# A change to a kernel

A Trainium2 kernel in raw Bass. Each change is traced through the code before it is run; then its result is given, and at the end why.

## The inputs

From the reference program:

~~~python
D_MODEL = 1024
BATCH = 1
SEQ = 512
DEPTH = 1
GRID_W = 64
Q_BLOCK = 128
ROPE_THETA = 10000.0
EPS = 1e-6
H_A = 8
QK_NOPE = 64
QK_ROPE = 32
V_DIM_A = 64
Q_LORA = 256
KV_LORA = 128
H_B = 8
KV_B = 2
HD_B = 64
D_FF = 4 * D_MODEL
PLE_DIM = 256
IN_SPLITS = [Q_LORA, KV_LORA + QK_ROPE, H_B * HD_B, KV_B * HD_B, KV_B * HD_B, D_MODEL, D_MODEL]
D_IN = sum(IN_SPLITS)
DEPTH_2 = 2
N_A_LAYERS = DEPTH_2 // 2
N_B_LAYERS = DEPTH_2 - N_A_LAYERS
GDN_HEADS = 8
GDN_DK = 128
GDN_DV = 128
GDN_QK_WIDTH = GDN_HEADS * GDN_DK
GDN_V_WIDTH = GDN_HEADS * GDN_DV
GDN_CONV = 4
GDN_CHUNK = 64
GDN_IN_WIDTH = 2 * GDN_QK_WIDTH + 2 * GDN_V_WIDTH + 2 * GDN_HEADS
FOX_HEADS = 16
FOX_HD = 64
FOX_WIDTH = FOX_HEADS * FOX_HD
FOX_QBLOCK = 128
KV_WIDTH = 2 * FOX_WIDTH + FOX_HEADS
D_FF_2 = int(math.ceil(8 * D_MODEL / 3 / 256) * 256)
RMS_EPS = 1e-6
_drawn_inputs = setup_inputs
def setup_inputs(seed=0):
    out = dict(first_inputs(seed))
    for name, value in second_inputs(seed + 1).items():
        if name != "x":
            out[name + "_2"] = value
    return out
def setup_inputs(seed=0):
    import zlib
    import numpy as np
    out = dict(_drawn_inputs(seed))
    spreads = {}
    factors = {'g_mix': 4.895, 'g_qa': 8.0, 'g_kva': 5.612, 'g_qn': 8.0, 'g_kn': 8.0, 'g_ple': 25.83}
    for name, (base, spread) in spreads.items():
        noise = np.random.default_rng([zlib.crc32(name.encode()), seed]).standard_normal(out[name].shape)
        drawn = base * np.exp(spread * noise) if base else spread * noise
        out[name] = __import__('jax').numpy.asarray(drawn.astype(out[name].dtype))
    for name, factor in factors.items():
        out[name] = (out[name] * factor).astype(out[name].dtype)
    return out
~~~

## The kernel

This version passes the check below. Parts that the changes do not touch are left out, as marked.

~~~python
import math
import numpy as np
P = 128
T = 512
TT = T // P
D = 1024
DT = D // P
EPS = 1e-6
GRID_W = 64
ROPE_THETA = 10000.0
HEADS = 8
NOPE, ROPE, DV_A = 64, 32, 64
# ... lines 13 to 27 left out
SOLVE = 32
# ... lines 29 to 88 left out
class Stage:
# ... lines 90 to 93 left out
    def sem(self, name):
        s = self.stack.enter_context(self.nc.semaphore(f"{self.label}_{name}"))
        self.sems.append(s)
        return s
# ... lines 98 to 129 left out
        self.products = enter(nc.semaphore("products_done"))
# ... lines 131 to 136 left out
        self.total = n
        self.width, self.tiles_before, tiles = [], [0], 0
        for _, segments in plan:
# ... lines 140 to 302 left out
def build_program(nc, w, plan, constants, tables, out):
# ... lines 304 to 320 left out
    with ctx:
        weights = Weights(nc, enter, plan, w["weights"])
# ... lines 323 to 327 left out
        psum = enter(nc.psum_tensor("psum", [P, 8, T], f32))
# ... lines 329 to 358 left out
        def front(gates, split, q_a, k_a, v_a, qk_b, v_b):
# ... lines 360 to 379 left out
            with stage("front", 152) as s:
# ... lines 381 to 391 left out
                swapped, scaled, turned_scaled, in_place = [s.sem(n) for n in ("swapped", "scaled", "turned_scaled", "in_place")]
# ... lines 393 to 399 left out
                with nc.Block() as block:
                    @block.sync
                    def _(sp):
                        weights.load(sp, 0)
                        sp.dma_start(gains[:], w["gains"]).then_inc(gains_in, 16)
                        for n in range(4):
                            sp.dma_start(x[:, 2 * n:2 * n + 2, :], w["x"][:, 2 * n:2 * n + 2, :]).then_inc(x_in[n], 16)
                        sp.dma_start(const[:], constants[:, 0:N_SMALL_CONST]).then_inc(const_in, 16)
                        weights.load(sp, 1)
                        sp.dma_start(table[:], tables.rearrange("n p t -> p n t")).then_inc(table_in, 16)
                        sp.dma_start(conv[:], w["conv"]).then_inc(conv_in, 16)
                        weights.load_for(sp, "mixer_in")
                        weights.load_for(sp, "latent_up")
                        weights.load_for(sp, "gates")
                    @block.tensor
                    def _(pe):
# ... lines 416 to 520 left out
                    def _(act):
# ... lines 522 to 574 left out
                    def _(pool):
                        pool.wait_ge(weights.products, weights.tiles_before[latent_chunk + 1])
                        pool.wait_ge(in_place, 1)
                        for h in range(HEADS):
                            nc.gpsimd.tensor_copy(k_a[NOPE:DQ_A, h, :], k_pe[NOPE:DQ_A, :])
                        for h in range(HEADS):
                            tile, buffer, _, _ = jobs[1 + h // 4]
                            rows = slice(h % 4 * ROPE, (h % 4 + 1) * ROPE)
                            if h % 4 == 0:
                                pool.wait_ge(scaled, 2 + h // 4)
                                pool.wait_ge(turned_scaled, 2 + h // 4)
                            nc.gpsimd.tensor_tensor(out=q_a[NOPE:DQ_A, h, :], in0=tile[rows], in1=buffer[rows], op=ALU.add)
                    @block.vector
                    def _(dve):
# ... lines 589 to 698 left out
        def attention(label, pairs, out_split, forget=False, prob=None, decayed=None, at=None):
# ... lines 700 to 702 left out
            with stage(label, at) as s:
# ... lines 704 to 722 left out
                with nc.Block() as block:
                    @block.tensor
                    def _(pe):
# ... lines 726 to 775 left out
                    def _(dve):
                        def maximum(step):
                            if step >= len(steps):
                                return
                            pair, qt = steps[step]
                            n = keys(qt)
                            for head in range(2):
                                u = 2 * step + head
                                dve.wait_ge(scored, u + 1)
                                if forget:
                                    if u == 0:
                                        pair.wait_decay(dve)
                                    if u >= 4:
                                        dve.wait_ge(exp_ready, u - 3)
                                    nc.vector.tensor_tensor_reduce(
                                        out=decayed[:, u % 4, 0:n], in0=psum[:, u % 4, 0:n], in1=pair.decay(head, n), scale=-1.0,
                                        scalar=3.0e38, op0=ALU.add, op1=ALU.min, accum_out=small[:, 0, u:u + 1]).then_inc(max_ready, 1)
                                else:
                                    nc.vector.tensor_reduce(small[:, 0, u:u + 1], psum[:, u % 4, 0:n], AX.X, ALU.max,
                                                            negate=True).then_inc(max_ready, 1)
                        def finish(step):
                            pair, qt = steps[step]
                            if qt == last_of_pair:
                                dve.wait_ge(high_ready, step // TT + 1)
                                nc.vector.tensor_tensor(out=out_split[:, 1, pair.out, :], in0=psum[:, result_bank(step), :],
                                                        in1=out_split[:, 0, pair.out, :].bitcast(f32),
                                                        op=ALU.subtract).then_inc(stored, 1)
                        maximum(0)
                        maximum(1)
                        for step in range(len(steps)):
                            dve.wait_ge(exp_ready, 2 * step + 2)
                            nc.vector.reciprocal(small[:, 2, 2 * step:2 * step + 2],
                                                 small[:, 1, 2 * step:2 * step + 2]).then_inc(inverted, 1)
                            n = keys(steps[step][1])
                            dve.wait_ge(inverted, step + 1)
                            for u in (2 * step, 2 * step + 1):
                                nc.vector.tensor_scalar(prob_tiles[:, u % 6, 0:n], prob_tiles[:, u % 6, 0:n], small[:, 2, u:u + 1], None,
                                                        ALU.mult).then_inc(normed, 1)
                            maximum(step + 2)
                            if step >= 2:
                                finish(step - 2)
                        finish(len(steps) - 1)
                    @block.scalar
                    def _(act):
                        if forget:
                            nc.scalar.copy(identity_16[:], identity).then_inc(bias_ready, 1)
                            nc.scalar.copy(bias_16[:], constant("causal_bias")).then_inc(bias_ready, 1)
                        def exponent(step):
                            if step >= len(steps):
                                return
                            pair, qt = steps[step]
                            n = keys(qt)
                            for head in range(2):
                                u = 2 * step + head
                                act.wait_ge(max_ready, u + 1)
                                if u >= 6:
                                    act.wait_ge(turned, u - 5)
                                source = decayed[:, u % 4, 0:n] if forget else psum[:, u % 4, 0:n]
                                nc.scalar.activation(prob_tiles[:, u % 6, 0:n], source, ACT.Exp, bias=small[:, 0, u:u + 1],
                                                     scale=-1.0 if forget else 1.0,
                                                     accum_out=small[:, 1, u:u + 1]).then_inc(exp_ready, 1)
                        def finish(step):
                            pair, qt = steps[step]
                            if qt == last_of_pair:
                                act.wait_ge(attended, step + 1)
                                nc.scalar.copy(out_split[:, 0, pair.out, :], psum[:, result_bank(step), :]).then_inc(high_ready, 1)
                        exponent(0)
                        for step in range(len(steps)):
                            exponent(step + 1)
                            if step >= 2:
                                finish(step - 2)
                            n = keys(steps[step][1])
                            for u in (2 * step, 2 * step + 1):
                                act.wait_ge(turned, u + 1)
                                if step >= 3:
                                    act.wait_ge(attended, step - 2)
                                nc.scalar.copy(prob_t[:, u % 6, 0:n], psum[:, 4 + u % 2, 0:n]).then_inc(turned_act, 1)
                        finish(len(steps) - 1)
# ... lines 854 to 1071 left out
        class Mlp:
# ... lines 1073 to 1091 left out
            def tensor(self, pe):
# ... lines 1093 to 1121 left out
                pe.wait_ge(self.before.added, 6)
# ... lines 1123 to 1134 left out
            def scalar(self, act):
                weights.split_high(act, Chunk(self.start + 2))
                for half in range(2):
                    for i in range(self.half_tiles):
# ... lines 1139 to 1142 left out
                        if n >= 2:
                            act.wait_ge(self.squared, n - 1)
                        nc.scalar.activation(self.relu[:, i % 2, :], psum[:, self.bank_of(half, i), :], ACT.Relu).then_inc(self.rectified, 1)
                        act.wait_ge(self.squared, n + 1)
# ... lines 1147 to 1154 left out
                for m in range(DT):
                    act.wait_ge(self.added, DT + m + 1)
# ... lines 1157 to 1162 left out
            def vector(self, dve):
                def scale(half, m):
                    n = DT * half + m
                    dve.wait_ge(weights.products, weights.tiles_before[self.down_chunk(half, self.half_chunks - 1)] + m + 1)
                    if n >= 2:
                        dve.wait_ge(self.added, n - 1)
                    nc.vector.tensor_tensor(out=self.scaled[:, m % 2, :], in0=psum[:, self.out_bank[m], :], in1=self.entry.factor[:],
                                            op=ALU.mult).then_inc(self.read, 1)
                def add(half, m):
                    dve.wait_ge(self.read, DT * half + m + 1)
                    nc.vector.tensor_tensor(out=x[:, m, :], in0=self.scaled[:, m % 2, :], in1=x[:, m, :],
                                            op=ALU.add).then_inc(self.added, 1)
# ... lines 1175 to 1177 left out
                for half in range(2):
                    for i in range(self.half_tiles):
# ... lines 1180 to 1183 left out
                        nc.vector.tensor_tensor(out=self.square[:, i % 2, :], in0=self.relu[:, i % 2, :], in1=self.relu[:, i % 2, :],
                                                op=ALU.mult).then_inc(self.squared, 1)
# ... lines 1186 to 1211 left out
        class Embedding:
            def __init__(self, s, p_tiles, p_split, kept):
                self.p_tiles, self.p_split, self.kept, self.start = p_tiles, p_split, kept, weights.start["ple"]
                self.p_in, self.high_ready, self.low_ready, self.read = [s.sem(f"p_{n}") for n in ("in", "high_ready", "low_ready", "read")]
# ... lines 1216 to 1239 left out
        class PleGate:
            def __init__(self, s, entry, embedding, following, rings):
# ... lines 1242 to 1245 left out
                self.read, self.tanh_ready, self.gated_ready, self.added = [
                    s.sem(f"ple_{n}") for n in ("read", "tanh_ready", "gated_ready", "added")]
# ... lines 1248 to 1267 left out
            def scalar(self, act):
# ... lines 1269 to 1274 left out
                for t in range(DT + 1):
# ... lines 1276 to 1280 left out
                    if 1 <= t < DT:
                        act.wait_ge(self.added, t)
# ... lines 1283 to 1286 left out
                act.wait_ge(self.added, DT)
                self.following.square(act, DT - 1)
                self.following.first_high(act, DT - 1)
            def vector(self, dve):
# ... lines 1291 to 1294 left out
                for t in range(DT + 2):
# ... lines 1296 to 1303 left out
                    if 1 <= t <= DT:
                        dve.wait_ge(self.tanh_ready, t)
                        if t >= 3:
                            dve.wait_ge(self.added, t - 2)
# ... lines 1308 to 1311 left out
                        nc.vector.tensor_tensor(out=x[:, t - 1, :], in0=x[:, t - 1, :], in1=self.gated[:, (t - 1) % 2, :],
                                                op=ALU.add).then_inc(self.added, 1)
# ... lines 1314 to 1318 left out
        class FinalEntry:
            sum_bank, factor_bank, residual_bank = 6, 7, 6
            def __init__(self, s, first_split, split, scratch, residual_factor):
# ... lines 1322 to 1326 left out
                (self.gains_ready, self.first_high_done, self.first_low_done, self.squared, self.gain_squared, self.accumulated,
                 self.gain_accumulated, self.summed, self.steps, self.rooted, self.inverted, self.spread, self.factor_ready,
                 self.residual_spread, self.residual_ready, self.scaled, self.high_done, self.low_done) = [s.sem(f"final_{n}") for n in (
# ... lines 1330 to 1348 left out
            def square(self, act, t):
# ... lines 1350 to 1352 left out
                nc.scalar.activation(square_sum[:] if t == 0 else self.squares[:, t % 2, :], x[:, t, :], ACT.Square).then_inc(self.squared, 1)
                nc.scalar.activation(self.gain_sum if t == 0 else self.gain_squares[:, t % 2, :], x[:, t, :], ACT.Square,
                                     scale=gain("g_final", t)).then_inc(self.gain_squared, 1)
            def accumulate(self, dve, t):
                if t == 0:
                    return
                dve.wait_ge(self.squared, t + 1)
# ... lines 1360 to 1377 left out
            def factors(self, dve):
                mean, inverse, ratio, under_root, inverted = (self.stat[:, 0, :], self.stat[:, 2, :], self.stat[:, 3, :],
                                                              self.stat[:, 0:2, :], self.stat[:, 6:8, :])
                dve.wait_ge(self.summed, 1)
                nc.vector.tensor_scalar(mean, psum[:, self.sum_bank, 0:TT], 1.0 / D, EPS, ALU.mult, ALU.add).then_inc(self.steps, 1)
                dve.wait_ge(self.steps, 1)
                nc.vector.reciprocal(inverse, mean).then_inc(self.steps, 1)
# ... lines 1385 to 1390 left out
                dve.wait_ge(self.rooted, 1)
                nc.vector.reciprocal(inverted, self.stat[:, 4:6, :]).then_inc(self.inverted, 1)
            def roots(self, act):
                act.wait_ge(self.steps, 4)
                nc.scalar.activation(self.stat[:, 4:6, :], self.stat[:, 0:2, :], ACT.Sqrt).then_inc(self.rooted, 1)
            def spread_factors(self, pe):
                pe.wait_ge(self.inverted, 1)
# ... lines 1398 to 1412 left out
            def high(self, act, t):
                act.wait_ge(self.scaled, t + 1)
                nc.scalar.copy(self.split[:, 0, t, :], self.ring[:, t % 4, :]).then_inc(self.high_done, 1)
            def operand(self, dve):
                dve.wait_ge(self.factor_ready, 1)
                for t in range(DT + 1):
                    if t < DT:
                        nc.vector.scalar_tensor_tensor(out=self.ring[:, t % 4, :], in0=x[:, t, :], scalar=self.gains[:, t:t + 1],
                                                       in1=self.factor, op0=ALU.mult, op1=ALU.mult).then_inc(self.scaled, 1)
# ... lines 1422 to 1430 left out
        class Closing:
            def __init__(self, s, prefix, gain_after, out_bank, last_tiles, ring, factor, following,
                         next_chunk, next_squares, floor=None):
# ... lines 1434 to 1438 left out
                (self.squared, self.accumulated, self.saved, self.summed, self.mean, self.root, self.inverted) = [
                    s.sem(f"{prefix}_{n}") for n in (
                        "squared", "accumulated", "saved", "result_summed", "result_mean", "result_root", "result_inverted")]
                (self.spread, self.factor_copied, self.scaled_ready) = [
                    s.sem(f"{prefix}_{n}") for n in ("result_spread", "factor_copied", "scaled_ready")]
                self.added, self.next_squared, self.next_summed, self.part_summed, self.part_mean = [
                    s.sem(f"{prefix}_{n}") for n in ("added", "next_squared", "next_summed", "part_summed", "part_mean")]
            def tensor(self, pe):
# ... lines 1447 to 1452 left out
                pe.wait_ge(self.squared, DT)
# ... lines 1454 to 1457 left out
                pe.wait_ge(self.inverted, 1)
# ... lines 1459 to 1463 left out
            def load_roots(self, act):
                nc.scalar.activation(self.stat[:, 3, 0:1], ones, ACT.Sqrt)
            def square(self, act, m):
                act.wait_ge(weights.products, self.last_tiles + m + 1)
# ... lines 1468 to 1470 left out
                nc.scalar.activation(target, psum[:, self.out_bank[m], :], ACT.Square).then_inc(self.squared, 1)
# ... lines 1472 to 1474 left out
            def scalar(self, act):
                act.wait_ge(self.mean, 1)
                nc.scalar.activation(self.stat[:, 1, :], self.stat[:, 0, :], ACT.Sqrt).then_inc(self.root, 1)
                act.wait_ge(self.scaled_ready, 1)
                nc.scalar.copy(self.factor[:], psum[:, self.out_bank[1], :]).then_inc(self.factor_copied, 1)
                for m in range(DT):
                    act.wait_ge(self.added, m + 1)
# ... lines 1482 to 1484 left out
            def accumulate(self, dve, m):
                dve.wait_ge(self.squared, m + 1)
# ... lines 1487 to 1490 left out
            def factors(self, dve):
# ... lines 1492 to 1494 left out
                if self.floor is None:
                    nc.vector.tensor_scalar(stat[:, 0, :], part, 1.0 / D, EPS, ALU.mult, ALU.add).then_inc(self.part_mean, 1)
                else:
                    nc.vector.scalar_tensor_tensor(out=stat[:, 0, :], in0=part, scalar=1.0 / D, in1=self.floor,
# ... lines 1499 to 1501 left out
                nc.vector.scalar_tensor_tensor(out=stat[:, 0, :], in0=psum[:, self.out_bank[1], 0:TT], scalar=1.0 / D, in1=stat[:, 0, :],
                                               op0=ALU.mult, op1=ALU.add).then_inc(self.mean, 1)
                dve.wait_ge(self.root, 1)
                nc.vector.reciprocal(stat[:, 2, :], stat[:, 1, :]).then_inc(self.inverted, 1)
            def scale(self, dve, m):
                target = self.scaled[:, m % 4, :]
# ... lines 1508 to 1519 left out
            def add(self, dve, m, added):
                dve.wait_ge(self.scaled_ready, m + 1)
                nc.vector.tensor_tensor(out=x[:, m, :], in0=x[:, m, :], in1=self.scaled[:, m % 4, :], op=ALU.add).then_inc(added, 1)
            def vector(self, dve):
                self.factors(dve)
                for m in range(DT):
                    self.scale(dve, m)
                    if m >= 2:
                        self.entry.low(dve, m - 2)
                    self.add(dve, m, self.added)
                for m in (DT - 2, DT - 1):
                    self.entry.low(dve, m)
                for m in range(1, DT):
                    dve.wait_ge(self.next_squared, m + 1)
                    if m >= 2:
                        dve.wait_ge(self.next_summed, m - 1)
                    nc.vector.tensor_tensor(out=square_sum[:], in0=square_sum[:], in1=self.next_squares[:, m, :],
                                            op=ALU.add).then_inc(self.next_summed, 1)
        class TokenClosing:
            def __init__(self, s, banks, last_tiles, floor, turned_x, end_gain, results, junk):
# ... lines 1540 to 1549 stand in the diff
                for m in range(DT):
                    last = nc.tensor.transpose(psum[:, 6 + m // 4, m % 4 * P:(m % 4 + 1) * P], x[:, m, j * P:(j + 1) * P], identity)
                last.then_inc(self.x_turned, 1)
            def keep_x(self, act, j):
                act.wait_ge(self.x_turned, j + 1)
                nc.scalar.copy(self.turned_x[:, j, :].rearrange("p (b c) -> p b c", b=2), psum[:, 6:8, :]).then_inc(self.x_kept, 1)
            def load_gain(self, sp, tiles):
                sp.wait_ge(weights.products, tiles)
                sp.dma_start(self.end_gain[:], w["end_gain"]).then_inc(self.gain_in, 16)
# ... lines 1559 to 1565 stand in the diff
                nc.scalar.activation(self.stat[:, 4, 0:1], ones, ACT.Sqrt)
# ... lines 1567 to 1573 stand in the diff
                        act.wait_ge(weights.products, self.last_tiles + n + 1)
                        if n >= 2:
                            act.wait_ge(self.squared, n - 1)
                        nc.scalar.activation(self.junk[:, half, :], psum[:, self.banks[n], :], ACT.Square,
                                             accum_out=self.stat[:, 0, n:n + 1]).then_inc(self.squared, 1)
# ... lines 1579 to 1615 stand in the diff
                self.split, self.closing, self.before, self.chunks = split, closing, before, DT // 2
            def sync(self, sp):
                weights.load_for(sp, self.label)
            def tensor(self, pe):
                start, split, before, out_bank = self.start, self.split, self.before, self.closing.out_bank
                def free(bank):
                    if before is not None:
                        before.wait_bank(pe, bank)
                    return bank
                pe.wait_ge(weights.low_ready, start + 1)
                high, low = weights.parts(Chunk(start), DT)
                for k in range(DT):
                    if before is not None:
                        before.wait_tile(pe, k)
                    for m in range(2):
                        sl = slice(m * P, (m + 1) * P)
                        last = product(psum[:, free(out_bank[m]) if k == 0 else out_bank[m], :], (high[:, k, sl], low[:, k, sl]),
                                       (split[:, 0, k, :], split[:, 1, k, :]), k == 0, k == DT - 1)
# ... lines 1634 to 1639 left out
                self.closing.tensor(pe)
            def scalar(self, act):
                weights.split_high(act, Chunk(self.start + 1))
                self.closing.load_roots(act)
                for c in range(self.chunks):
                    self.closing.square(act, 2 * c)
                    self.closing.square(act, 2 * c + 1)
                    if c + 2 <= self.chunks:
                        weights.split_high(act, Chunk(self.start + c + 2))
                    if c + 2 == self.chunks:
                        weights.split_high(act, Chunk(self.closing.next_chunk))
                self.closing.scalar(act)
            def vector(self, dve):
                weights.split_low_vector(dve, self.start + 1)
                for c in range(self.chunks):
                    for m in (2 * c, 2 * c + 1):
                        if 1 <= m < DT - 1:
                            self.closing.accumulate(dve, m)
                    if c + 2 <= self.chunks:
                        weights.split_low_vector(dve, self.start + c + 2)
                    if c + 2 == self.chunks:
                        weights.split_low_vector(dve, self.closing.next_chunk)
                self.closing.vector(dve)
        class GatedFeedForward:
            def __init__(self, s, label, entry, before, closing, hidden, ring):
                self.label, self.start, self.entry, self.before, self.closing = label, weights.start[label], entry, before, closing
                self.f_tiles, self.down_chunks = D_FF2 // P, D_FF2 // 256
                self.hidden, self.by_tokens = hidden, isinstance(closing, TokenClosing)
                self.gate, self.tanh, self.gated, self.inner = [ring[:, at:at + 2, :] for at in (0, 2, 4, 6)]
                (self.gate_ready, self.tanh_ready, self.gated_ready, self.inner_ready, self.high_ready, self.hidden_ready) = [
                    s.sem(f"{label}_{n}") for n in (
# ... lines 1671 to 1677 left out
            def tensor(self, pe):
                start, f_tiles, split, bank_of, hidden = self.start, self.f_tiles, self.entry.split, self.bank_of, self.hidden
                self.entry.first_chunks(pe, start, (0, 1, 2, 3))
                self.entry.sum_squares(pe, self.before.next_summed)
# ... lines 1682 to 1685 left out
                for f in range(3, f_tiles):
# ... lines 1687 to 1691 left out
                    if self.by_tokens and f in self.turns:
                        if f == 4:
                            pe.wait_ge(self.before.added, DT)
                            pe.wait_ge(self.entry.factor_ready, 1)
                        self.closing.turn_x(pe, self.turns.index(f))
                for c in range(self.down_chunks):
# ... lines 1698 to 1700 left out
                    for m in range(DT):
                        if c == 0:
                            if m < 2:
                                pe.wait_ge(self.entry.factor_ready, 1)
                                if self.by_tokens:
                                    pe.wait_ge(self.closing.x_kept, TT)
                            else:
                                pe.wait_ge((self.gate_ready, self.inner_ready)[m % 2], f_tiles - 3 + m // 2)
                        for k in range(2):
                            first, end = c == k == 0, c == self.down_chunks - 1 and k == 1
                            if self.by_tokens:
                                j, half = m // 2, m % 2
                                token, sl = slice(j * P, (j + 1) * P), slice(half * T, (half + 1) * T)
                                last = product(psum[:, self.closing.banks[m], :], [hidden[:, n, 2 * c + k, token] for n in range(2)],
# ... lines 1715 to 1747 left out
            def vector(self, dve):
# ... lines 1749 to 1751 left out
                dve.wait_ge(entry.mean, 1)
# ... lines 1753 to 1792 left out
        def gdn_project(ahead_of, split, qkv, z2, lower, columns, scratch, kept, spare, inverses):
# ... lines 1794 to 1812 left out
            with stage("gdn_in", 133) as s:
# ... lines 1814 to 1828 left out
                (bank_free, tap_done, convolved, tanh_ready, activated, z_read, squared, rows_summed, rows_logged, logs_turned, selector_ready, consts_in, col_dve, col_act, col_pe,
                 rows_written, diff_ready, diff_exp, kk_done, lower_ready, solver_in, made, taken, eye_in, rows_at) = [s.sem(n) for n in (
# ... lines 1831 to 1833 left out
                grown_in = [s.sem(f"grown_in_{n}") for n in range(2)]
                blocks_out, written, zeroed = s.sem("blocks_out"), s.sem("written"), s.sem("zeroed")
                ba_ready, ba_turned, first_scaled = s.sem("ba_ready"), s.sem("ba_turned"), s.sem("first_scaled")
# ... lines 1837 to 1848 left out
                with nc.Block() as block:
                    @block.sync
                    def _(sp_):
# ... lines 1852 to 1904 left out
                    def _(pe):
                        def row_sums(side):
                            pe.wait_ge(squared, GH * (side + 1))
# ... lines 1908 to 2006 left out
                    def _(act):
# ... lines 2008 to 2020 left out
                        for o in range(n_tiles):
# ... lines 2022 to 2033 left out
                            if 1 <= o <= GH or GH + 5 <= o < 2 * GH + 5:
                                i = o - 1 if o <= GH else o - 5
                                act.wait_ge(activated, i + 1)
                                nc.scalar.activation(squares_of(i), qkv[:, order[i], :], ACT.Square).then_inc(squared, 1)
# ... lines 2038 to 2065 left out
                    def _(pool):
                        nc.gpsimd.memset(selector[:], 0.0).then_inc(selector_ready, 1)
                        nc.gpsimd.memset(log_floor[:, 0:1], 4.0 * EPS)
                        nc.gpsimd.memset(log_floor[:, 1:2], 4.0 * EPS * P)
                        pool.wait_ge(selector_ready, 1)
                        nc.gpsimd.memset(selector[:, 31:32], 1.0).then_inc(selector_ready, 1)
                        pool.wait_ge(lower_ready, 2 * TT)
                        pool.wait_ge(logs_turned, 2)
                        pool.wait_ge(col_act, 7)
                        pool.wait_ge(rows_out, 16)
                        nc.gpsimd.memset(inverse[:], 0.0).then_inc(zeroed, 1)
                        nc.gpsimd.memset(inverse_t[:, 1:TT, :, :], 0.0).then_inc(zeroed, 1)
                        pool.wait_ge(taken, SOLVE - 1)
                        nc.gpsimd.memset(inverse_t[:, 0, :, :], 0.0).then_inc(zeroed, 1)
                    @block.vector
                    def _(dve):
# ... lines 2082 to 2110 left out
                        def solve(j):
# ... lines 2112 to 2118 left out
                            rest, done = SOLVE - 1 - j, j + 1
# ... lines 2120 to 2225 left out
        class GdnChain:
            def __init__(self, s, qkv, z2, lower, columns, kept, spare, inverses, split):
                NH = TT * GH
                to_rows, _, _, _, inverse_in, rows_out = kept
# ... lines 2230 to 2423 left out
                def gpsimd(pool):
                    for n in range(1, TT):
                        pool.wait_ge(growth_ready, n)
                        wait_job(pool, ("qk", n, 1))
                        nc.gpsimd.tensor_tensor(out=qkv[:, 0:GH, n * P:(n + 1) * P], in0=qkv[:, 0:GH, n * P:(n + 1) * P], in1=growth[:],
                                                op=ALU.mult).then_inc(qg_ready, 1)
# ... lines 2430 to 2507 left out
                def vector(dve):
# ... lines 2509 to 2580 left out
                    def sums(n):
                        at = slice(n * GH, (n + 1) * GH)
                        for half in range(2):
                            heads = slice(4 * half, 4 * half + 4)
                            dve.wait_ge(squared, 2 * n + half + 1)
# ... lines 2586 to 2588 left out
                        nc.vector.tensor_scalar(stat[:, 1, at], stat[:, 0, at], 1.0 / P, EPS, ALU.mult, ALU.add).then_inc(mean, 1)
                    def gate(n):
                        dve.wait_ge(root, n + 1)
                        at = slice(n * GH, (n + 1) * GH)
                        nc.vector.reciprocal(stat[:, 3, at], stat[:, 2, at]).then_inc(inverted, 1)
                        dve.wait_ge(inverted, n + 1)
# ... lines 2595 to 2600 left out
                    def last_sum(half):
# ... lines 2602 to 2604 left out
                        dve.wait_ge(squared, 2 * n + half + 1)
                        nc.vector.tensor_reduce(stat[:, 0, at], squares[:, heads, :], AX.X, ALU.add).then_inc(summed, 1)
                        dve.wait_ge(summed, 2 * n + half + 1)
                        nc.vector.tensor_scalar(stat[:, 1, at], stat[:, 0, at], 1.0 / P, EPS, ALU.mult, ALU.add).then_inc(mean, 1)
                    def last_gate(half):
# ... lines 2610 to 2612 left out
                        nc.vector.reciprocal(stat[:, 3, at], stat[:, 2, at]).then_inc(inverted, 1)
                        dve.wait_ge(inverted, n + half + 1)
# ... lines 2615 to 2668 left out
        class ForgetIn:
            def __init__(self, s, entry, before, query_gain, query_split, keys, queries, values, minus_c, minus_c_in, rows):
# ... lines 2671 to 2675 left out
                self.kept = nc.dram_tensor("minus_c_rows", (FOX_HEADS, T), f32, kind="Internal").ap()
                (self.query_high, self.query_low, self.evicted, self.values_read, self.bias_in, self.gated, self.step,
                 self.exp_ready, self.ln_ready, self.written) = [s.sem(n) for n in (
# ... lines 2679 to 2830 left out
        turned_x, end_gain = place("turned_x", 0, [P, TT, D]), place("end_gain", 32, [P, D])
# ... lines 2832 to 2869 left out
        kept = [nc.dram_tensor(name, shape, f32, kind="Internal").ap() for name, shape in (
            ("gdn_rows", (2, TT * GH, P)), ("gdn_blocks", (4, TT, GH, SOLVE, SOLVE)),
            ("gdn_inverse", (4, TT, GH, SOLVE, SOLVE)), ("gdn_inverse_t", (4, TT, GH, SOLVE, SOLVE)))]
        kept.append(enter(nc.semaphore("gdn_inverse_in")))
        kept.append(enter(nc.semaphore("gdn_rows_out")))
        minus_c_in = enter(nc.semaphore("minus_c_loaded"))
        gdn_project(ahead_of, split, qkv, z2, lower, columns, scratch, kept, spare, (inverse, inverse_t))
        def feed_forward_entry(s, layer):
            return NextEntry(s, f"ffn{layer}", lambda t: gain("pre_ffn_norm_2", layer * DT + t), split, factor, 6, 7)
        def projection(s, label, layer, entry, operand, before=None):
            closing = Closing(s, label, lambda t: gain("post_mix_norm_2", layer * DT + t), tuple(range(DT)),
                              weights.tiles_before[weights.start[label]], ring, factor, following=entry,
                              next_chunk=weights.start[f"ffn{layer}"] + 1, next_squares=late)
            return Projection(s, label, operand, closing, before)
        def feed_forward(s, layer, entry, before, following=None, next_chunk=None, next_squares=None):
            label = f"ffn{layer}"
            banks, last_tiles = (6, 7, 2, 3, 4, 5, 0, 1), weights.tiles_before[weights.end(label) - 1]
            if following is None:
                closing = TokenClosing(s, banks, last_tiles, entry.stat[:, 3, :], turned_x, end_gain, end_results, end_junk)
            else:
                closing = Closing(s, label, lambda t: gain("post_ffn_norm_2", layer * DT + t), banks, last_tiles, ring, factor,
                                  following, next_chunk, next_squares, entry.stat[:, 3, :])
            return GatedFeedForward(s, label, entry, before, closing, hidden, ring)
# ... lines 2893 to 2896 left out
        with stage("mixed", 154) as s:
# ... lines 2898 to 2901 left out
            ffn = feed_forward(s, 0, ffn_entry, mix_out.closing, fox_entry, weights.start["fox_in"] + 1, keys)
            fox_in = ForgetIn(s, fox_entry, ffn.closing, lambda t: gain("pre_mix_norm_2", DT + t), query_split, keys,
                              queries, values, minus_c, minus_c_in, ring)
            with nc.Block() as block:
                @block.tensor
                def _(pe):
                    chain.tensor(pe)
                    mix_out.tensor(pe)
                    ffn.tensor(pe)
                    fox_in.tensor(pe)
                @block.sync
                def _(sp):
                    chain.sync(sp)
                    mix_out.sync(sp)
                    ffn.sync(sp)
                    fox_in.sync(sp)
                @block.gpsimd
                def _(pool):
                    chain.gpsimd(pool)
                @block.scalar
                def _(act):
                    chain.scalar(act)
                    mix_out.scalar(act)
                    ffn.scalar(act)
                    fox_in.scalar(act)
                @block.vector
                def _(dve):
                    chain.vector(dve)
                    mix_out.vector(dve)
                    ffn.vector(dve)
                    fox_in.vector(dve)
        attention("fox", [ForgetPair(n, queries, keys, values, minus_c, minus_c_in) for n in range(FOX_HEADS // 2)],
                  split, forget=True, prob=ring[:, 0:6, :], decayed=decayed, at=0)
        with stage("last", 154) as s:
            ffn_entry = feed_forward_entry(s, 1)
            fox_out = projection(s, "fox_out", 1, ffn_entry, split)
            ffn = feed_forward(s, 1, ffn_entry, fox_out.closing)
            with nc.Block() as block:
                @block.sync
                def _(sp):
                    fox_out.sync(sp)
                    ffn.sync(sp)
                    ffn.closing.load_gain(sp, weights.tiles_before[ffn.start + ffn.f_tiles])
                    ffn.closing.store(sp)
                @block.tensor
                def _(pe):
                    fox_out.tensor(pe)
                    ffn.tensor(pe)
                @block.scalar
# ... lines 2951 to 2959 stand in the diff
                    ffn.vector(dve)
def kernel(**inputs):
    import concourse.bacc as bacc
    from concourse import mybir
    from concourse.bass_utils import run_bass_kernel_spmd
    nc = bacc.Bacc("TRN2", target_bir_lowering=False, num_devices=1, dynamic_dma_scratch_size=1024)
    inputs = {name: np.asarray(value) for name, value in inputs.items()}
    packed, plan = pack_weights(weight_plan(inputs))
    laid_out = {
        "x": feature_tiles(inputs["x"][0]),
        "p": feature_tiles(inputs["p"][0, 0]),
        "gains": gain_columns(inputs),
        "conv": np.ascontiguousarray(inputs["gdn_conv_2"][0].reshape(N_CONV, P).T),
        "weights": packed,
        "head_rows": np.tile(np.stack([inputs["gdn_a_log_2"][0], inputs["gdn_dt_bias_2"][0]])[None], (P, 1, 1)),
        "gate_gain": np.tile(inputs["gdn_out_norm_2"].reshape(1, P), (P, 1)),
        "end_gain": np.tile(inputs["post_ffn_norm_2"].reshape(2, 1, D)[1], (P, 1)),
# ... lines 2977 to 2987 left out
    out = nc.dram_tensor("out", (TT, P, D), mybir.dt.float32, kind="ExternalOutput").ap()
    build_program(nc, handles, plan, constants, tables, out)
    result = run_bass_kernel_spmd(nc, [arrays], core_ids=[0])
    return np.asarray(result.results[0]["out"]).reshape(1, T, D)
~~~

## The check

Each version is built for the chip and then run in the instruction-level simulator with its race detector on. The run must end, and the outputs must be finite and agree with the reference within bounds. A version can fail by a data race, a semaphore race, a deadlock, NaN or inf, wrong values, a read of memory that it has not written, or a refusal by the build. The simulator fills memory that was never written with NaN and refuses most reads of bytes that still belong to an earlier tile. The race detector takes semaphore waits and drains, with what follows from them, as order. Queue order serves between TensorE's matmuls and transposes, except in the row-tile case below; on another engine it does not order a compute instruction's write after an earlier compute instruction's read, whatever the distance. It also counts as data races, when nothing orders them, two engines on one PSUM bank and 32-partition quadrant, reads included; two matmuls from different row tiles of one tiling mode into one bank and quadrant; and two Pool instructions in which different Q7 cores both read or both write the same 16 partitions, the cores being counted from each operand's start partition. A wait on an engine's compute instruction covers its earlier compute instructions. Most reads of SBUF or PSUM bytes last written under another tensor's name are refused, padding included.

## Change 1, to the kernel above

~~~diff
--- before.py
+++ after.py
@@ -1540,10 +1540,9 @@
                 self.banks, self.last_tiles, self.floor = banks, last_tiles, floor
                 self.turned_x, self.end_gain, self.results, self.junk = turned_x, end_gain, results, junk
                 self.stat = s.sbuf("end_stat", [P, 5, 2 * TT], f32)
-                (self.gain_in, self.x_turned, self.x_kept, self.squared, self.total, self.mean, self.rooted, self.inverted, self.scaled,
-                 self.first_added, self.second_added, self.stored) = [s.sem("end_" + n) for n in (
-                    "gain_in", "x_turned", "x_kept", "squared", "total", "mean", "rooted", "inverted", "scaled", "first_added",
-                    "second_added", "stored")]
+                (self.gain_in, self.x_turned, self.x_kept, self.squared, self.half_mean, self.mean, self.rooted, self.inverted,
+                 self.scaled, self.added, self.stored) = [s.sem("end_" + n) for n in (
+                    "gain_in", "x_turned", "x_kept", "squared", "half_mean", "mean", "rooted", "inverted", "scaled", "added", "stored")]
             def turn_x(self, pe, j):
                 if j >= 1:
                     pe.wait_ge(self.x_kept, j)
@@ -1559,7 +1558,7 @@
             def store(self, sp):
                 for j in range(TT):
                     for half in range(2):
-                        sp.wait_ge((self.first_added, self.second_added)[half], j + 1)
+                        sp.wait_ge(self.added, 2 * j + half + 1)
                         sp.dma_start(out[j, :, half * T:(half + 1) * T], self.results[:, 2 * j + half, :]).then_inc(self.stored, 16)
                 sp.wait_ge(self.stored, 16 * 2 * TT)
             def load_roots(self, act):
@@ -1567,7 +1566,7 @@
             def scalar(self, act):
                 def root(j):
                     act.wait_ge(self.mean, j + 1)
-                    nc.scalar.activation(self.stat[:, 2, j:j + 1], self.stat[:, 1, j:j + 1], ACT.Sqrt).then_inc(self.rooted, 1)
+                    nc.scalar.activation(self.stat[:, 2, j:j + 1], self.stat[:, 1, 2 * j + 1:2 * j + 2], ACT.Sqrt).then_inc(self.rooted, 1)
                 for j in range(TT):
                     for half in range(2):
                         n = 2 * j + half
@@ -1579,37 +1578,37 @@
                         if half == 0 and j >= 1:
                             root(j - 1)
                 root(TT - 1)
-            def gpsimd(self, pool):
-                for j in range(TT):
-                    pool.wait_ge(self.scaled, 2 * j + 1)
-                    nc.gpsimd.tensor_tensor(out=self.results[:, 2 * j, :], in0=self.results[:, 2 * j, :], in1=self.turned_x[:, j, 0:T],
-                                            op=ALU.add).then_inc(self.first_added, 1)
             def vector(self, dve):
                 stat = self.stat
-                def add(j):
-                    dve.wait_ge(self.scaled, 2 * j + 2)
-                    nc.vector.tensor_tensor(out=self.results[:, 2 * j + 1, :], in0=self.results[:, 2 * j + 1, :],
-                                            in1=self.turned_x[:, j, T:2 * T], op=ALU.add).then_inc(self.second_added, 1)
-                dve.wait_ge(self.gain_in, 16)
-                dve.wait_ge(self.x_kept, TT)
-                for j in range(TT):
-                    dve.wait_ge(self.squared, 2 * j + 2)
-                    nc.vector.tensor_tensor(out=stat[:, 0, 2 * j:2 * j + 1], in0=stat[:, 0, 2 * j:2 * j + 1],
-                                            in1=stat[:, 0, 2 * j + 1:2 * j + 2], op=ALU.add).then_inc(self.total, 1)
-                    dve.wait_ge(self.total, j + 1)
-                    nc.vector.scalar_tensor_tensor(out=stat[:, 1, j:j + 1], in0=stat[:, 0, 2 * j:2 * j + 1], scalar=1.0 / D,
-                                                   in1=self.floor[:, j:j + 1], op0=ALU.mult, op1=ALU.add).then_inc(self.mean, 1)
-                    if j >= 1:
-                        add(j - 1)
+                def gained(n):
+                    dve.wait_ge(self.squared, n + 1)
+                    nc.vector.tensor_tensor(out=self.results[:, n, :], in0=psum[:, self.banks[n], :],
+                                            in1=self.end_gain[:, n % 2 * T:(n % 2 + 1) * T], op=ALU.mult).then_inc(self.scaled, 1)
+                def part_of_mean(n, before, done):
+                    dve.wait_ge(self.squared, n + 1)
+                    nc.vector.scalar_tensor_tensor(out=stat[:, 1, n:n + 1], in0=stat[:, 0, n:n + 1], scalar=1.0 / D, in1=before,
+                                                   op0=ALU.mult, op1=ALU.add).then_inc(done, 1)
+                def close(j):
                     dve.wait_ge(self.rooted, j + 1)
                     nc.vector.reciprocal(stat[:, 3, j:j + 1], stat[:, 2, j:j + 1]).then_inc(self.inverted, 1)
                     dve.wait_ge(self.inverted, j + 1)
                     for half in range(2):
                         n = 2 * j + half
-                        nc.vector.scalar_tensor_tensor(out=self.results[:, n, :], in0=psum[:, self.banks[n], :], scalar=stat[:, 3, j:j + 1],
-                                                       in1=self.end_gain[:, half * T:(half + 1) * T], op0=ALU.mult,
-                                                       op1=ALU.mult).then_inc(self.scaled, 1)
-                add(TT - 1)
+                        dve.wait_ge(self.scaled, n + 1)
+                        nc.vector.scalar_tensor_tensor(out=self.results[:, n, :], in0=self.results[:, n, :], scalar=stat[:, 3, j:j + 1],
+                                                       in1=self.turned_x[:, j, half * T:(half + 1) * T], op0=ALU.mult,
+                                                       op1=ALU.add).then_inc(self.added, 1)
+                dve.wait_ge(self.gain_in, 16)
+                dve.wait_ge(self.x_kept, TT)
+                for j in range(TT):
+                    part_of_mean(2 * j, self.floor[:, j:j + 1], self.half_mean)
+                    gained(2 * j)
+                    if j >= 1:
+                        close(j - 1)
+                    dve.wait_ge(self.half_mean, j + 1)
+                    part_of_mean(2 * j + 1, stat[:, 1, 2 * j:2 * j + 1], self.mean)
+                    gained(2 * j + 1)
+                close(TT - 1)
         class Projection:
             def __init__(self, s, label, split, closing, before=None):
                 self.start, self.label = weights.start[label], label
@@ -2951,9 +2950,6 @@
                 def _(act):
                     fox_out.scalar(act)
                     ffn.scalar(act)
-                @block.gpsimd
-                def _(pool):
-                    ffn.closing.gpsimd(pool)
                 @block.vector
                 def _(dve):
                     fox_out.vector(dve)
~~~

### Trace

1. The diff, hunk by hunk.
 - `__init__`: semaphores `total`, `first_added`, `second_added` go; `half_mean` and `added` come. Twelve become eleven.
 - `store`: the wait becomes `added >= 2*j + half + 1`.
 - `scalar.root`: the source column moves from `stat[:, 1, j]` to `stat[:, 1, 2j+1]`.
 - `gpsimd` is removed; `vector` is rewritten into `gained`, `part_of_mean`, `close`. It touches `stat` rows 0 to 3, `results`, `psum` banks (6,7,2,3,4,5,0,1), `end_gain`, `turned_x`, `floor`.
 - The stage loses its `@block.gpsimd` block.

2. Shapes. `stat` is [P, 5, 8]. Row 1 is now indexed by n = 0..7, which fits 2*TT = 8. Row 2 takes j = 0..3, row 3 takes j = 0..3, and row 4 column 0 is the dummy Sqrt target. `floor` is `entry.stat[:, 3, :]`, read at column j as before. No index leaves its row.

3. Vector order by hand.
 - j=0: wait `squared>=1`; M0 writes `stat[1,0]`, `half_mean`=1. G0 writes `results[0]`, `scaled`=1. Wait `half_mean>=1`; wait `squared>=2`; M1 writes `stat[1,1]` from `stat[0,1]` and `stat[1,0]`, `mean`=1. G1, `scaled`=2.
 - j=1: wait `squared>=3`; M2, G2 (`scaled`=3). close(0): `rooted>=1`, reciprocal to `stat[3,0]`, `inverted`=1, then `scaled>=1`, add to `results[0]`, `added`=1; `scaled>=2`, `added`=2. Then `half_mean>=2`, M3, G3.
 - j=3: M6, G6, close(2), M7, G7; then close(3) waits `rooted>=4`, `inverted>=4`, `scaled>=7` and 8, `added` reaches 8.
 The formula: floor + s0/D + s1/D equals (s0+s1)/D + floor. The result is (psum*gain)*inverse + turned_x, equal to the old psum*inverse*gain + x.

4. Does the scalar side wait on something that the vector reaches later? Scalar order: Square n=0, Square n=1; for j=1 Square n=2 waits `squared >= 1`, then root(0) stands after half 0. root(0) waits `mean>=1`, which needs M1, which needs only `squared>=2`. Vector's close(0) needs `rooted>=1`, after Square 2. At j=1 the vector waits `squared>=3` before close(0), and Square 2 is ahead of root(0) on the scalar queue. Then Square 3 follows root(0), and M3 follows close(0). j=3: Square 6, root(2) needs `mean>=3` = M5, issued before M6. Square 7, root(3) needs `mean>=4` = M7, needing `squared>=8`. Each wait is met from earlier work, so no cycle appears.

5. Is `root(j)` reading the right column? `stat[1, 2j+1]` is written by the M that increments `mean` to j+1. Only the odd parts go to `self.mean`. Correct, and ordered by `mean >= j+1`.

6. PSUM bank conflict: does G_n read bank `banks[n]` while ScalarE or TensorE uses it? Square n reads it; G_n waits `squared >= n+1`, a ScalarE completion count, so it follows Square n. Square n waits `weights.products >= last_tiles + n + 1`, the end of the product into that bank. Bank 6 and 7 were earlier used by `turn_x` and `keep_x`; those precede the down product through `x_kept >= TT`. Nothing later on the PE writes those banks, since the stage is last. A Square of n+1 uses another bank. The lines between the hunks at 1567 and 1579 match the older ones. The order holds.

7. Do Squares still write `junk[:, half, :]` safely? The wait `squared >= n-1` covers Square n-2 on the same half. Unchanged; the vector never touches `junk`. Accumulators: `stat[0,n]` is written by ScalarE and now only read by the vector; formerly it was overwritten. `squared >= n+1` covers the read.

8. In-place and same-engine hazards on the vector.
 - `results[n]`: G_n writes, close's add reads and overwrites; `scaled >= n+1` is waited. Elementwise same-address in place reads as the old Pool add did.
 - `stat[1,2j]` is read by M(2j+1) after `half_mean >= j+1`.
 - `stat[3,j]` as pointer scalar follows `inverted >= j+1`.
 - Write after an earlier read: no column of `stat` and no `results` slot is rewritten except in place by its own add.
 Each of these semaphores is raised by the vector alone.

9. Does `results` overlap memory with live readers? `end_results` and `end_junk` come from lines left out, and the first write moves a little earlier: formerly G_0 came after `squared>=2`, `rooted>=1`, `inverted>=1`; now after `squared>=1`. What remains is whether old bytes under `results` (hidden, ring, keys or another place) are still read then. `results[0]` written while TensorE still runs the later products of the last down chunk is the question: before, G_0 waited for `squared>=2` and root(0), which in the old code needed `mean>=1` and came after Square 2, so `squared>=3`, i.e. products up to last_tiles+3. The tail tiles 3..7 were still running then. Any buffer such as `hidden` read by those tiles would already race in the passing version. Bytes that no tile after 2 reads would be `hidden[:, n, k, token]` slices for j=0, in the same tensor as the others, interleaved by token. Down weights for the last chunk are read in halves, each by every second m. So an overlap newly exposed would need bytes read by tile 1 or 2 and by no later tile; both halves of `results[0]` overlapping only token 0 columns is not possible for a contiguous 2 KiB run. The `place` line of `end_results` is not printed, but this closes most of it. `results[1]`, formerly written after G_0, now follows `squared>=2`; same argument.

10. `end_gain` and `turned_x` waits: `gain_in >= 16` and `x_kept >= TT` stand before the loop, so G and close read loaded data. `turned_x` is written by ScalarE and finished. `floor` is read by M0 after `squared>=1`; its writer is the vector or another engine; formerly it was read with the same kind of cover.

11. Store. `added` = 2j+half+1 counts in the order 0,1,2,…, so half 0 of j waits for exactly its add, and completion of one covers earlier vector ones. DMA reads `results[2j+half]`, never rewritten after. `stored` total 128 waits for all. `added` has one incrementing engine. `self.closing.added` is a new attribute: does anything use it? `GatedFeedForward.tensor` reads `self.before.added`, which is fox_out's Closing. `x_kept` is still named. The `self.by_tokens` users appear to use `turn_x`, `keep_x`. No printed user of the old names remains.

12. Legality. G: tensor_tensor with one PSUM input and one SBUF input. M: scalar_tensor_tensor with an immediate scalar and two [P,1] SBUF inputs, all at partition 0. close: pointer scalar, two SBUF inputs at partition 0. The Trainium skill limits VectorE to one PSUM tensor input, which holds. Removing the Pool block removes no wait of other engines: only `store` waited on `first_added`.

13. Weighing: the riskiest access is G_0 reading bank 6 and writing `results[0]` earlier; `dve.wait_ge(self.squared, n + 1)` closes the bank, and unprinted placement leaves a small doubt. The forecast is that the version passes.

Verdict before the run: it passes the check (chance of passing: 90 in 100).

### Result

The version passed the check. It also gave the right result on a Trainium2 chip.

## Why change 1 passed

A near version failed with a data race:

~~~text
PsumBankConflict: PSUM bank conflict (core 0): Activation READ(psum) and the earlier DVE READ(psum) both use PSUM bank 6, partitions 0-31, and nothing orders them: the earlier instruction is DVE instruction #1674 and engine Activation is only synchronized with DVE instructions through #1673.
Prior Instruction I-17580 : DVE TensorTensor wait:S[products_done]>=587 out=[dt.float32@end_results_set:[[4096, 128], [1, 512]]] in=[dt.float32@psum_set+3072:[[4096, 128], [1, 512]], dt.float32@end_gain_set:[[1024, 128], [1, 512]]] op=AluOpType.mult  update:S[last_end_scaled]++1
[cut]
~~~

From that version to this one:

~~~diff
--- before.py
+++ after.py
@@ -1582,5 +1582,5 @@
                 stat = self.stat
                 def gained(n):
-                    dve.wait_ge(weights.products, self.last_tiles + n + 1)
+                    dve.wait_ge(self.squared, n + 1)
                     nc.vector.tensor_tensor(out=self.results[:, n, :], in0=psum[:, self.banks[n], :],
                                             in1=self.end_gain[:, n % 2 * T:(n % 2 + 1) * T], op=ALU.mult).then_inc(self.scaled, 1)
@@ -1602,14 +1602,11 @@
                 dve.wait_ge(self.x_kept, TT)
                 for j in range(TT):
+                    part_of_mean(2 * j, self.floor[:, j:j + 1], self.half_mean)
                     gained(2 * j)
-                    part_of_mean(2 * j, self.floor[:, j:j + 1], self.half_mean)
                     if j >= 1:
                         close(j - 1)
                     dve.wait_ge(self.half_mean, j + 1)
-                    if j < TT - 1:
-                        gained(2 * j + 1)
                     part_of_mean(2 * j + 1, stat[:, 1, 2 * j:2 * j + 1], self.mean)
-                    if j == TT - 1:
-                        gained(2 * j + 1)
+                    gained(2 * j + 1)
                 close(TT - 1)
         class Projection:
~~~

The riskiest place is the shared PSUM read: for each `n`, ScalarE's Square and the vector's `gained(n)` both read bank `banks[n]`, all partitions. `gained` now opens with `dve.wait_ge(self.squared, n + 1)`. `squared` is raised by the Square itself, so its count n+1 means Square n has completed before the vector reads the bank.

The near version waited in `gained` on `weights.products` instead. That orders the read after the matmuls only; the Square waits on the same count, so both readers could start together. The message names this: the DVE `TensorTensor` with `wait:S[products_done]>=587`, `update:S[last_end_scaled]++1`, and an Activation read, both on bank 6, partitions 0-31, with nothing between them. Bank 6 is `banks[0]`, so the pair is `gained(0)` and, likely, Square 0. In this version `part_of_mean` also stands ahead of `gained`, waiting for the same `squared` count.

The rule that decides is that two engines may not access one bank and quadrant unordered, reads included. The message states it, and the Trainium skill's PSUM page agrees: ScalarE-read with VectorE-read raised the collision on hardware. This version also ran right on a chip; the near version on a chip is not run.

The trace in hindsight. Step 6 decided it: it asks about bank `banks[n]` and closes it with `squared >= n+1` as a ScalarE completion count. Steps 3 and 4 recount correctly: `half_mean` and `mean` reach 4, `scaled` and `added` reach 8, and each wait is met by earlier work.

Unproved: step 10, "`floor` is read by M0 after `squared>=1`; its writer is the vector or another engine" leaves the writer unnamed; that line rested on a guess, as the entry's writer is left out. Step 9 rested on unprinted placement of `end_results`, and step 6 partly on lines between hunks, which the kernel listing prints. The pass settles, for the simulator, the doubt about the earlier write to `results[0]`; the chip run gave the right result too.

To carry over. When a VectorE read of a PSUM bank is moved earlier, check that it and any ScalarE read of that bank and quadrant are ordered one after the other, as here by a wait on the Square's completion, and not merely each behind the matmul that filled it: two reads collide too.
